# A change to a kernel

A Trainium2 kernel in raw Bass. Each change is traced through the code before it is run; then its result is given, and at the end why.

## The inputs

From the reference program:

~~~python
D_MODEL = 1024
BATCH = 1
SEQ = 256
DEPTH = 2
D_MIX = D_MODEL
S5_WIDTH = D_MIX // 2
S5_GROUP_CH = 16
S5_GROUPS = S5_WIDTH // S5_GROUP_CH
S5_STATE = 64
S5_CHUNK = 128
GLA_WIDTH = D_MIX - S5_WIDTH
GLA_HEADS = 4
GLA_DK = GLA_WIDTH // 2
GLA_HEAD_K = GLA_DK // GLA_HEADS
GLA_HEAD_V = GLA_WIDTH // GLA_HEADS
GLA_GATE_RANK = 16
GLA_GATE_TAU = 16.0
GLA_CHUNK = 64
IN_SPLITS = (S5_WIDTH, S5_WIDTH + GLA_DK, S5_WIDTH + 2 * GLA_DK, S5_WIDTH + 2 * GLA_DK + GLA_WIDTH, S5_WIDTH + 2 * GLA_DK + 2 * GLA_WIDTH)
IN_COLS = S5_WIDTH + 2 * GLA_DK + 2 * GLA_WIDTH + GLA_GATE_RANK
D_FF = 7 * D_MODEL // 2
N_EXPERTS = 8
TOP_K = 2
N_DENSE = (DEPTH + 1) // 2
N_MOE = DEPTH // 2
DN_ALPHA = (2.0 * DEPTH) ** 0.25
DN_BETA = (8.0 * DEPTH) ** -0.25
N_MOD = 6
MOD_STD = 0.1
LN_EPS = 1e-5
RMS_EPS = 1e-6
CHUNK = 64
Q_BLOCK = 128
N_MEM = 256
EPS = 1e-6
DA_HEADS = 4
DA_DIM = 64
DA_VDIM = 2 * DA_DIM
SB_HEADS = 4
SB_DIM = 64
MLA_HEADS = 4
MLA_NOPE = 64
MLA_ROPE = 32
MLA_V = 64
def setup_inputs(seed=0):
    out = dict(first_inputs(seed))
    for name, value in second_inputs(seed + 1).items():
        if name != "x":
            out[name + "_2"] = value
    return out
def setup_inputs(seed=0):
    import zlib
    import numpy as np
    out = dict(_drawn_inputs(seed))
    spreads = {}
    factors = {'mod_b': 2.893,
     's5_lam_re': 64.0,
     's5_lam_im': 40.216,
     's5_log_dt': 4.942,
     's5_b_re': 25.698,
     's5_b_im': 45.076,
     's5_c_re': 8.0,
     's5_c_im': 20.488,
     's5_b_glu': 8.0,
     'gla_b_alpha': 8.0,
     'gla_head_gain': 4.893,
     'moe_b_router': 3.514,
     'mix_norm_g_2': 3.693,
     'da_q_norm_g_2': 8.0,
     'da_k_norm_g_2': 8.0,
     'da_lambda_2': 2.681,
     'da_subln_g_2': 8.0,
     'sb_out_g_2': 8.0,
     'mla_cq_norm_g_2': 8.0,
     'mla_ckv_norm_g_2': 6.389,
     'mla_q_norm_g_2': 8.0,
     'mla_k_norm_g_2': 8.0,
     'mla_out_g_2': 8.0,
     'memx_norm_g_2': 8.0,
     'mem_norm_g_2': 8.0,
     'mem_q_norm_g_2': 8.0,
     'mem_k_norm_g_2': 8.0,
     'ffn_norm_g_2': 3.627}
    for name, (base, spread) in spreads.items():
        noise = np.random.default_rng([zlib.crc32(name.encode()), seed]).standard_normal(out[name].shape)
        drawn = base * np.exp(spread * noise) if base else spread * noise
        out[name] = jnp.asarray(drawn.astype(out[name].dtype))
    for name, factor in factors.items():
        out[name] = (out[name] * factor).astype(out[name].dtype)
    return out
~~~

## The kernel

This version passes the check below. Parts that the changes do not touch are left out, as marked.

~~~python
import math
import numpy as np
import concourse.bass as bass
from concourse import mybir
from contextlib import ExitStack
F32 = mybir.dt.float32
F32R = mybir.dt.float32r
ALU = mybir.AluOpType
ACT = mybir.ActivationFunctionType
AX = mybir.AxisListType
ADD, SUB, MUL, MAX, MIN = ALU.add, ALU.subtract, ALU.mult, ALU.max, ALU.min
D, F, L = 1024, 3584, 2
NE = 8
ALPHA = (2.0 * L) ** 0.25
INC1, INC2 = 2064, 2720
# ... lines 16 to 18 left out
AR_N = 14848
# ... lines 20 to 24 left out
K_ID, K_J, K_MASK = 0, 128, 256
# ... lines 26 to 32 left out
K_QM = K_UP + 128
K_HM = K_QM + 4
K_N = K_HM + 2
# ... lines 36 to 80 left out
    def then_inc(self, signal, step=None):
        assert self.told is None, (signal.name, step)
        dry = self.eng.e is None
        self.told = (signal, signal.count(step, dry))
        if not dry:
            self.raw.then_inc(signal.sem, signal.by)
        return self
class Engine:
# ... lines 89 to 96 left out
    def wait_ge(self, signal, count, step=None):
        if self.e is not None:
            self.wait(signal, signal.value(count, step))
# ... lines 100 to 128 left out
    def tt(self, o, a, b, op):
        return self.did(lambda: self.e.tensor_tensor(o, a, b, op))
    def ts(self, o, a, s1, s2, op0, op1=None):
        if s2 is None:
            return self.did(lambda: self.e.tensor_scalar(o, a, s1, None, op0))
        return self.did(lambda: self.e.tensor_scalar(o, a, s1, s2, op0, op1))
    def stt(self, o, a, s, b, op0, op1):
        return self.did(lambda: self.e.scalar_tensor_tensor(out=o, in0=a, scalar=s, in1=b, op0=op0, op1=op1))
# ... lines 137 to 142 left out
    def ms(self, o, val):
        return self.did(lambda: self.e.memset(o, val))
# ... lines 145 to 148 left out
    def act(self, o, a, f, bias=0.0, scale=1.0, acc=None):
        if acc is None:
            return self.did(lambda: self.e.activation(o, a, f, bias=bias, scale=scale))
        return self.did(lambda: self.e.activation(o, a, f, bias=bias, scale=scale, accum_out=acc))
class Tensor(Engine):
    ordered = False
    def mm(self, o, l, r, start, stop):
        return self.did(lambda: self.e.matmul(o, l, r, start=start, stop=stop))
# ... lines 157 to 160 left out
    def tr(self, o, a, perm):
        return self.did(lambda: self.e.transpose(o, a, perm))
class Load:
    def __init__(self, dst, src, slot, use):
        self.dst, self.src, self.slot, self.use = dst, src, slot, use
        self.parts, self.raw, self.before = [], None, None
class Part:
    def __init__(self, i, load, src, hi, lo, kk, k0, last):
        self.i, self.load, self.src, self.hi, self.lo, self.kk, self.k0, self.last = i, load, src, hi, lo, kk, k0, last
class Weights:
# ... lines 171 to 178 left out
    def plan(self, key, src, kt, n, raw=False):
# ... lines 180 to 224 left out
    def los(self, v, n):
        for p in self.parts[self.next_lo:self.next_lo + n]:
            v.wait_ge(self.hi, p.i + 1)
            v.tt(p.lo, p.src, p.hi.bitcast(F32), SUB).then_inc(self.lo)
        self.next_lo += n
def weave(order, **strands):
    for c in order:
        next(strands[c], None)
    for c in strands:
        assert next(strands[c], "end") == "end", (c, order)
def build(nc, w):
    ctx = ExitStack()
    with ctx:
# ... lines 238 to 243 left out
        KC = sb("KC", K_N)
# ... lines 245 to 248 left out
        with nc.sbuf_tensor("HF", [128, 4096], F32) as HF:
            pass
        HTR = sbr("HTR", 4096).rearrange("p (z n) -> p z n", z=2)
        with nc.sbuf_tensor("WF", [128, 2 * NCV * CV], F32) as WF:
            pass
        WH, WL = sbr("WH", NCV * CV), sbr("WL", NCV * CV)
        MOD = sb("MOD", 6144)
        ROWS = sb("ROWS", 3584)
        RG = sb("RG", RING * SLOT)
        PC = sb("PC", 384)[:, :].rearrange("p (n c) -> p n c", n=12)
        ST = sb("ST", 512)
        CB = sb("CB", 512)
        BLK = sb("BLK", 256)
        with nc.sbuf_tensor("AR", [128, AR_N], F32) as AR:
# ... lines 263 to 269 left out
        PS = ctx.enter_context(nc.psum_tensor("PS", [128, 8, 512], F32))
# ... lines 271 to 273 left out
        IDN = KC[:, K_ID:K_ID + 128]
# ... lines 275 to 278 left out
        def sm(a, n):
            return SMALL[:, a:a + n]
# ... lines 281 to 298 left out
        W = Weights(signal, "", RG, WH, WL)
# ... lines 300 to 361 left out
        hm_pe, hm_v, hm_a = signal("h_mod_pe"), signal("h_mod_v"), signal("h_mod_a")
# ... lines 363 to 375 left out
        def a_mod(a, l, n):
# ... lines 377 to 381 left out
            a.act(row, PS[0:1, 3, :], ACT.Copy).then_inc(mod_a)
# ... lines 383 to 392 left out
        def pe_cols(pe, k):
# ... lines 394 to 397 left out
            pe.tr(PS[:, 3, 0:m], ST[0:m, 384:512], KC[0:m, K_ID:K_ID + m]).then_inc(cols_pe)
        def v_cols(v, k):
            l, n0, n1, sent = COLS[k]
            a_, b_ = 48 * l + 4 * n0, 48 * l + 4 * n1
            v.wait_ge(cols_pe, k + 1)
            v.tt(MC[:, a_:b_], PS[:, 3, 0:b_ - a_], MB[:, a_:b_], ADD)
            c = 48 * l + 8 * (1 if n0 == 0 else 4)
            v.ts(MC[:, c:c + 8], MC[:, c:c + 8], 1.0, None, ADD).then_inc(cols_v)
        def a_gate(a, l, i, dst):
# ... lines 407 to 410 left out
            a.dma(dst, rowb(mrow[l, i * 1024:(i + 1) * 1024])).then_inc(gate_in)
            a.dma(ROWS[:, 2560:3584], rowb(w["mod_b"][l, i * 1024:(i + 1) * 1024])).then_inc(gate_in)
        def v_gate(v, l, i, dst):
            k = 2 * l + (i == 5)
            v.wait_ge(gate_in, 2 * k + 2)
            v.tt(dst, dst, ROWS[:, 2560:3584], ADD)
            v.ts(dst, dst, 1.0, None, ADD).then_inc(gate_v)
# ... lines 418 to 424 left out
        def v_h_mod(v, r, l, isc):
            def scaled(q):
# ... lines 427 to 431 left out
                x.then_inc(hm_v, f"t{q}")
            def low(q):
                v.wait_ge(hm_a, r, f"h{q}")
                v.tt(HT8[1][:, 2 * q:2 * q + 2, :], H[:, q % 2, 0:512].rearrange("p (k n) -> p k n", k=2),
                     HT8[0][:, 2 * q:2 * q + 2, :].bitcast(F32), SUB).then_inc(hm_v, f"l{q}")
# ... lines 437 to 444 left out
        def a_h_mod(a, r):
            for q in range(4):
# ... lines 447 to 453 stand in the diff
                i = first + j
                banks = (4, 5) if j % 2 == 0 else (6, 7)
                if j >= 2:
                    pe.wait_ge(proj_a, i - 1)
                    pe.wait_ge(proj_v, i - 1)
                for p in W.of[(*key, j)]:
                    pe.wait_ge(W.lo, p.i + 1)
                    for t in range(2):
                        for k in range(p.kk):
                            kk = p.k0 + k
                            ready(kk)
# ... lines 465 to 486 stand in the diff
            return a.act(ST[:, st + 64:st + 64 + n], ST[:, st:st + n], ACT.Sqrt)
        def v_rsqrt(v, dst, st, n):
            m, t = ST[:, st:st + n], ST[:, st + 64:st + 64 + n]
            v.rcp(dst, t)
            v.tt(t, dst, dst, MUL)
            v.tt(t, t, m, MUL)
            v.ts(t, t, -0.5, 1.5, MUL, ADD)
            return v.tt(dst, dst, t, MUL)
# ... lines 495 to 506 left out
        PR1 = AR[:, 0:4128].rearrange("p (t n) -> p t n", t=2)
# ... lines 508 to 523 left out
        def pe_gla(pe, l):
# ... lines 525 to 550 left out
            for i, (ch, c) in enumerate((ch, c) for ch in range(3) for c in range(2)):
# ... lines 552 to 554 left out
                pe.mm(PS[:, (2, 0)[i % 2], 0:256], KD[r0:r0 + 64, ch // 2, c * 128:(c + 1) * 128],
                      PR1[r0:r0 + 64, ch // 2, 1024 + c * 256:1280 + c * 256], True, True).then_inc(gla_pe, f"st{ch}{c}")
# ... lines 557 to 601 left out
        def v_gla(v, l):
# ... lines 603 to 636 left out
            for i, (ch, c) in enumerate((ch, c) for ch in range(3) for c in range(2)):
                v.wait_ge(gla_pe, l, f"st{ch}{c}")
                for hh in range(2):
                    p0 = hh * 64
                    src = PS[p0:p0 + 64, (2, 0)[i % 2], hh * 128:(hh + 1) * 128]
# ... lines 642 to 694 left out
        def a_gla(a, l):
# ... lines 696 to 700 left out
            a.act(qT, PS[:, 1, :].rearrange("p (c n) -> p c n", c=2), ACT.Copy, scale=0.125).then_inc(gla_a, "q")
# ... lines 702 to 707 left out
            a.act(sm(48, 8), bT.rearrange("p c (m s) -> p (c m) s", s=64)[:, :, 63], ACT.Exp).then_inc(gla_a, "ebl")
# ... lines 709 to 712 left out
            for c in range(2):
# ... lines 714 to 725 left out
                a.act(H[:, :, 512 + c * 256:768 + c * 256], two(PS[:, 0, :]), ACT.Copy).then_inc(gla_a, f"H{c}")
# ... lines 727 to 730 left out
            for t in range(2):
                a.act(GSC[:, t].rearrange("p h n -> p (h n)"), PR1[:, t, 1536:2048], ACT.Silu).then_inc(gla_a, f"silu{t}")
            yield
        def g_gla(g, l):
            for _ in range(6):
                yield
            for c in range(2):
# ... lines 738 to 746 left out
                yield
# ... lines 748 to 764 stand in the diff
        PO = [HF[0:63, (1024, 3072)[i]:(1024, 3072)[i] + 1024].rearrange("p (q s j h) -> p q s j h", q=2, j=4, s=4)
              for i in range(2)]
        Y2, W1 = COF.rearrange("p (q n) -> p q n", q=4), SIF.rearrange("p (q n) -> p q n", q=4)
        s5_pe, s5_v, s5_a = signal("s5_pe"), signal("s5_v"), signal("s5_a")
        sw_pe, sw_v, sw_a = signal("s5_weights_pe"), signal("s5_weights_v"), signal("s5_weights_a")
# ... lines 770 to 772 left out
        (P_TH, P_R, P_CR, P_CI, P_A1, P_B1, P_A2, P_B2, P_A3, P_B3, P_A4, P_B4) = range(12)
        AB = ((P_A1, P_B1), (P_A2, P_B2), (P_A3, P_B3), (P_A4, P_B4))
# ... lines 775 to 780 left out
        def four(b):
            return PS[:, b, :].rearrange("p (k n) -> p k n", k=4)
# ... lines 783 to 788 left out
        def v_s5_rows(v):
# ... lines 790 to 792 left out
            v.wait_ge(sw_a, 0, "dt")
            v.tt(v3(pr(2)), v3(pr(0)), dtb, MUL).then_inc(sw_v, "re")
            v.tt(v3(pr(3)), v3(pr(1)), dtb, MUL)
            v_angle(v, pr(8), pr(3), pr(9)).then_inc(sw_v, "ang")
# ... lines 797 to 802 left out
            v.wait_ge(sw_a, 0, "tanh")
# ... lines 804 to 809 left out
            v.wait_ge(sw_a, 0, "sin")
# ... lines 811 to 834 left out
            times(24, 25, (20, 21), (20, 21)).then_inc(sw_v, "rows")
            v.wait_ge(sw_pe, 0, "rows")
            v.cp(PC, PS[:, 1, 0:384].rearrange("p (n c) -> p n c", n=12)).then_inc(sw_v, "PC")
        def a_s5_rows_in(a):
            for dst, src in ((pr(0), w["s5_lam_re"].rearrange("l (j g) p -> (l j) (g p)", g=2)),
                             (pr(1), w["s5_lam_im"].rearrange("l (j g) p -> (l j) (g p)", g=2)),
                             (LDT, w["s5_log_dt"].rearrange("l (j g) -> (l j) g", g=2))):
                a.dma(dst, src).then_inc(s5_lam_in)
        def a_s5_rows(a):
            a.wait_ge(s5_lam_in, 3)
            a.act(LDT, LDT, ACT.Exp).then_inc(sw_a, "dt")
            a.wait_ge(sw_v, 0, "re")
            a.act(pr(4), pr(2), ACT.Tanh, scale=0.5).then_inc(sw_a, "tanh")
            a.wait_ge(sw_v, 0, "ang")
            a.act(pr(10), pr(8), ACT.Sin)
            a.act(pr(11), pr(8), ACT.Sin, scale=0.5).then_inc(sw_a, "sin")
        def pe_s5_rows(pe):
            pe.wait_ge(sw_v, 0, "rows")
# ... lines 853 to 871 stand in the diff
                    pe.wait_ge(sw_a if y[0] == "B" else sw_v, l, job(y))
                for q in range(4):
                    o = PS[:, b, q * 128:(q + 1) * 128]
                    if x[0] == "C":
                        pe.wait_ge(sw_v, l, "cx")
# ... lines 877 to 946 stand in the diff
                return PC[:, i, l * 16:(l + 1) * 16].rearrange("p (q j) -> p j q", j=4).unsqueeze(3).broadcast_to(
                    [128, 4, 4, 64])
            iota = KC[:, K_IOTA:K_IOTA + 64].unsqueeze(1).unsqueeze(1).broadcast_to([128, 4, 4, 64])
# ... lines 950 to 963 stand in the diff
                    for t in range(2):
                        x = pe.tr(PS[:, 4 + i, k * 256 + t * 128:k * 256 + t * 128 + 128],
                                  PR1[:, t, (2 * i + k) * 128:(2 * i + k + 1) * 128], IDN)
                x.then_inc(s5_pe, f"u{i}")
            yield
            pe.wait_ge(s5_v, l, "u0")
            pe.wait_ge(s5_a, l, "u1")
            pe.wait_ge(sw_a, l, "jobB31")
            for q in range(4):
                for z in range(2):
# ... lines 974 to 980 stand in the diff
            yield
# ... lines 982 to 996 stand in the diff
                b, o0 = 4 + q // 2, (q % 2) * 256
                if q == 0:
                    pe.wait_ge(s5_a, l, "P0")
                elif q == 2:
                    pe.wait_ge(s5_v, l, "P1")
                for d in range(4):
                    pe.mm(PS[:, b, o0 + 64 * d:o0 + 256], KW[:, d, q, :], uT(q)[:, 0:256 - 64 * d], d == 0, False)
# ... lines 1004 to 1007 left out
                if q % 2:
                    x.then_inc(s5_pe, f"y{q // 2}")
            yield
            yield
        def v_s5(v, l):
            v.wait_ge(s5_pe, l, "u0")
# ... lines 1014 to 1021 left out
            for j in range(4):
                v.wait_ge(s5_pe, l, f"v{j}")
# ... lines 1024 to 1036 left out
            v.tt(G1, G1, G3, SUB).then_inc(s5_v, "Hr")
            v.tt(G3, COF, G4, MUL)
            v.tt(G2, SIF, G2, MUL)
            v.tt(G3, G3, G2, ADD).then_inc(s5_v, "Hi")
            yield
            yield
            for q in (1, 3):
                v.wait_ge(s5_pe, l, f"P{q}")
# ... lines 1045 to 1053 left out
            for i in range(2):
                v.wait_ge(s5_a, l, f"g{i}")
                y = PS[:, 4 + i, :].rearrange("p (q n) -> p q n", q=2)
                v.stt(Y2[:, 2 * i:2 * i + 2, :], W1[:, 2 * i:2 * i + 2, :], 1.0, y, ADD, MUL).then_inc(s5_v, f"Y{i}")
        def a_s5(a, l):
            a.wait_ge(s5_pe, l, "u1")
            for k in range(2):
                x = a.act(uT(2 + k).rearrange("p (s c) -> p c s", s=4),
                          PS[:, 5, k * 256:(k + 1) * 256].rearrange("p (c s) -> p c s", s=4), ACT.Copy)
            x.then_inc(s5_a, "u1")
            yield
            a.wait_ge(sw_v, l + 1, "ang")
            a.act(COF, SIF, ACT.Abs)
            a.act(COF, COF, ACT.Sin, bias=COL[:, 0:1], scale=-1.0)
            a.act(SIF, SIF, ACT.Sin).then_inc(s5_a, "phases")
            yield
            yield
            yield
            yield
            yield
            for q in (0, 2):
                a.wait_ge(s5_pe, l, f"P{q}")
                a.act(PO[q // 2][:, 0].rearrange("p s j h -> p j s h"),
                      PS[0:63, 4 + q, :].rearrange("p (j s h) -> p j s h", j=4, s=4), ACT.Copy).then_inc(s5_a, f"P{q}")
            yield
            for i in range(2):
                a.wait_ge(s5_pe, l, f"y{i}")
                a.act(W1[:, 2 * i:2 * i + 2, :], PS[:, 4 + i, :].rearrange("p (q n) -> p q n", q=2), ACT.Square).then_inc(
                    s5_a, f"sq{i}")
            yield
            for i in range(2):
                a.wait_ge(s5_v, l, f"g{i}")
                a.act(W1[:, 2 * i:2 * i + 2, :], W1[:, 2 * i:2 * i + 2, :], ACT.Tanh,
                      scale=math.sqrt(2.0 / math.pi)).then_inc(s5_a, f"g{i}")
        def mods(l, chunk, cols, gate):
            for n in range(4, 12):
                chunk(l, n)
                yield
            cols(1 + 2 * l)
            yield
            if l == 0:
                for n in range(4):
                    chunk(1, n)
                    yield
                cols(2)
                yield
            gate(l, 2, GTM)
            yield
# ... lines 1102 to 1116 stand in the diff
                pass
        yT, yE, gE = hview(0, 4), tuple(HT8[z][:, 0:4, :] for z in range(2)), tuple(HT8[z][:, 4:8, :] for z in range(2))
        glu_pe, glu_v, glu_a = signal("glu_pe"), signal("glu_v"), signal("glu_a")
        def pe_transposes(pe, src, nb, banks, told, width=128, perm=IDN, rev=False, ready=None):
            for k0 in range(0, nb, 2):
                if ready is not None:
                    ready(k0)
                b = banks[k0 // 2]
                for k in range(min(2, nb - k0)):
                    for t in range(2):
                        c = (1 - t) if rev else t
                        x = pe.tr(PS[0:width, b, k * 256 + c * 128:k * 256 + c * 128 + 128],
                                  src[:, t, (k0 + k) * width:(k0 + k + 1) * width], perm)
                x.then_inc(*told(k0))
        def pair(b, k=2, width=128):
            return PS[0:width, b, 0:k * 256].rearrange("p (k n) -> p k n", k=k)
        def own_order(a):
# ... lines 1134 to 1140 stand in the diff
                pe.wait_ge(glu_v, l, "y")
                for o in range(4):
                    for k in range(p.kk):
                        kk = p.k0 + k
                        x = pe.mm3(PS[:, 4 + o, 0:256], p.h3[:, k, o * 128:(o + 1) * 128],
                                   p.l3[:, k, o * 128:(o + 1) * 128], yT[0][:, kk, :], yT[1][:, kk, :], kk == 0, kk == 3)
                x.then_inc(W.used)
            between()
            pe.wait_ge(glu_v, l, "g2")
            pe.wait_ge(glu_v, l, "e2")
            pe_matmul_out(pe, ("w_out", l), HT8, 8)
        def v_glu(v, l):
            W.los(v, 4)
            v.wait_ge(glu_a, l, "y")
            v.stt(yT[1], Y2, 0.5, yT[0].bitcast(F32), MUL, SUB).then_inc(glu_v, "y")
            for i, k0 in enumerate((0, 2)):
                v.wait_ge(glu_a, l, f"g{k0}")
                v.tt(gE[1][:, k0:k0 + 2, :], pair(i), gE[0][:, k0:k0 + 2, :].bitcast(F32), SUB).then_inc(glu_v, f"g{k0}")
            W.los(v, 2)
            for k0 in (0, 2):
                v.wait_ge(glu_a, l, f"t{k0}")
                v.stt(W1[:, k0:k0 + 2], W1[:, k0:k0 + 2], 1.0, Y2[:, k0:k0 + 2], ADD, MUL).then_inc(glu_v, f"z{k0}")
            for k0 in (0, 2):
                v.wait_ge(glu_a, l, f"e{k0}")
                for k in (k0, k0 + 1):
# ... lines 1166 to 1174 stand in the diff
            W.his(a, 2)
            a.wait_ge(W.used, W.of["glu", l][-1].i + 1)
            for k0 in (0, 2):
                for k in (k0, k0 + 1):
                    x = a.act(W1[:, k], PS[:, 4 + k, 0:256], ACT.Tanh, scale=0.5,
                              bias=sm(356 + 8 * l + k, 1))
                x.then_inc(glu_a, f"t{k0}")
            for k0 in (0, 2):
                a.wait_ge(glu_v, l, f"z{k0}")
                a.act(tokens(yE[0][:, k0:k0 + 2, :]), own_order(W1[:, k0:k0 + 2]), ACT.Copy, scale=0.25).then_inc(
                    glu_a, f"e{k0}")
# ... lines 1186 to 1197 left out
        def v_post_ln(v, r, gt, gain, bias, acc, between=nothing):
# ... lines 1199 to 1279 left out
        def v_ffn(v, up, down, nblk, r0, between=nothing):
# ... lines 1281 to 1333 left out
        def pe_second_in(pe):
            pe.wait_ge(gc_in, 5)
            pe.wait_ge(glu_v, 1, "z2")
            pe.tr(PS[:, 4, 0:64], CB[0:64, 256:384], KC[0:64, K_ID:K_ID + 64]).then_inc(rt_pe, "gains")
            pe.mm(PS[0:8, 5, 0:384], SMALL[0:32, 16:24], KC[0:32, K_OH:K_OH + 384], True, True).then_inc(rt_pe, "bias")
# ... lines 1339 to 1650 left out
        def pe_norm(pe, s_pe, s_v, r, xo, banks, ready=None):
# ... lines 1652 to 1695 left out
        def a_rows2(a, l):
            for at, n, name in ((R_DQ, 64, "da_q_norm_g"), (R_DK, 64, "da_k_norm_g"), (R_LP, 256, "da_lambda"),
# ... lines 1698 to 1700 left out
                src = g2(name, l)
# ... lines 1702 to 1783 left out
        def pe_diff(pe, l):
# ... lines 1785 to 1787 left out
            for z, part in ((0, "q"), (1, "k")):
                pe.wait_ge(da_v, l, part)
                pe_transposes(pe, PR2[:, :, z * 512:(z + 1) * 512], 4, ((0, 1), (2, 0))[z], lambda k0: (da_pe, f"t{part}{k0}"),
                              ready=(lambda k0: pe.wait_ge(da_v, l, "tq0") if k0 else None) if z else None)
# ... lines 1792 to 1925 left out
        def pe_stick(pe, l):
            yield
            def ready(i):
# ... lines 1929 to 2099 left out
        def pe_latent(pe, l):
# ... lines 2101 to 2119 left out
            for z, part in ((0, "q"), (1, "k")):
                pe.wait_ge(la_v, l, part)
                pe_transposes(pe, KQ[:, z], 4, ((5, 6), (7, 5))[z], lambda k0: (la_pe, f"t{part}{k0}"), width=96,
                              ready=(lambda k0: pe.wait_ge(la_v, l, "tq0") if k0 else None) if z else None)
# ... lines 2124 to 2272 left out
        FIRST = (0, 5, 10, 16)
        AHEAD1, AHEAD2 = (4, 4, 4, 1, 0), (4, 4, 4, 4, 2, 0)
        S5_BANKS = (0, 1, 2), (4, 5, 6, 7)
        def run(strand, pieces=100):
            for _ in range(pieces):
                next(strand, None)
# ... lines 2279 to 2282 left out
        def pe_program(pe):
# ... lines 2284 to 2289 left out
            pe.tr(PS[:, 0, 0:96], CB[0:96, 128:256], KC[0:96, K_ID:K_ID + 96]).then_inc(pro_pe)
            pe_cols(pe, 0)
# ... lines 2292 to 2308 stand in the diff
                    pe.wait_ge(ln_g, 2 * l, f"n{t}")
                pe_h_mod(pe, 2 * l + 1)
# ... lines 2311 to 2318 left out
            for l in range(L):
                pe.fence(ends)
                pe_norm(pe, nt_pe, nt_v, 3 * l, H, (4, 5, 6, 7))
                pe_project(pe, ("w_in2", l), INC2, FIRST[2 + l], lambda k: pe.wait_ge(nt_v, 3 * l, f"nl{k // 2}"))
# ... lines 2323 to 2336 left out
        def v_program(v):
            v.ms(COL[:, 0:1], math.pi / 2)
            v.ms(COL[:, 1:2], 1.0)
            v.wait_ge(c_in, 1)
            v.ts(sm(16, 8), CB[:, 0:8], -80.0, None, MAX, None).then_inc(silu_v, "clamped")
            v.wait_ge(silu_a, 1)
            v.ts(sm(16, 8), sm(16, 8), 1.0, None, ADD)
# ... lines 2344 to 2351 stand in the diff
            for l in range(L):
                v.fence(ends)
# ... lines 2354 to 2364 stand in the diff
                v_glu(v, l)
# ... lines 2366 to 2387 stand in the diff
                    v_moe(v, W, moe_pe, moe_v, moe_a, 0)
                    overflow(v, "v", lambda: (OW.los(v, 4), v_moe(v, OW, over_pe, over_v, over_a, 1)))
                    W.los(v, 4)
                v_post_ln(v, 2 * l + 1, GTF, ROWS[:, O_LMG:O_LMG + 1024], ROWS[:, O_LMB:O_LMB + 1024], ACC if l else None)
            v.fence(ends)
            for l in range(L):
# ... lines 2394 to 2402 left out
                W.los(v, 8)
# ... lines 2404 to 2408 left out
                v_norm_halves(v, nt_pe, nt_v, nt_a, 3 * l + 2, gcol(2, l))
                v_ffn(v, *ffn2(l)[1:], 8, 7 + 8 * l)
# ... lines 2411 to 2420 stand in the diff
            a_s5_rows(a)
            for n in range(4):
                a_mod(a, 0, n)
            a_cols(a, 0)
            for l in range(L):
                a.fence(ends)
                for dst, src in ((ROWS[:, O_HG:O_HG + 512], rowb(w["gla_head_gain"][l, :])),
# ... lines 2428 to 2430 left out
                                 (ST[0:16, 128:384], w["gla_w_alpha_up"][l, :, :])):
                    a.dma(dst, src).then_inc(rows_in)
# ... lines 2433 to 2458 stand in the diff
                a.dma(ROWS[:, O_LMG:O_LMG + 1024], rowb(w["ln_ffn_g"][l, :])).then_inc(rows_in)
                a.dma(ROWS[:, O_LMB:O_LMB + 1024], rowb(w["ln_ffn_b"][l, :])).then_inc(rows_in)
# ... lines 2461 to 2516 left out
        def sp_program(sp):
            sp.dma(CB[:, 0:8], w["c"].rearrange("o (k p) -> p (o k)", p=128)).then_inc(c_in)
# ... lines 2519 to 2536 left out
        def _(eng):
            pe_program(Tensor(eng, own["pe"], ENDS["pe"]))
        @block.vector
        def _(eng):
            v_program(Engine(eng, own["v"], ENDS["v"]))
        @block.scalar
        def _(eng):
            a_program(Engine(eng, own["a"], ENDS["a"]))
        @block.gpsimd
        def _(eng):
            g_program(Engine(eng, own["g"], ENDS["g"]))
        @block.sync
        def _(eng):
# ... lines 2550 to 2572 left out
~~~

## The check

Each version is built for the chip and then run in the instruction-level simulator with its race detector on. The run must end, and the outputs must be finite and agree with the reference within bounds. A version can fail by a data race, a semaphore race, a deadlock, NaN or inf, wrong values, a read of memory that it has not written, or a refusal by the build. The simulator fills memory that was never written with NaN and refuses most reads of bytes that still belong to an earlier tile.

## Change 1, to the kernel above

~~~diff
--- before.py
+++ after.py
@@ -447,7 +447,7 @@
                 a.wait_ge(hm_v, r, f"t{q}")
                 a.act(HT8[0][:, 2 * q:2 * q + 2, :], H[:, q % 2, 0:512].rearrange("p (k n) -> p k n", k=2),
                       ACT.Copy).then_inc(hm_a, f"h{q}")
-        def pe_project(pe, key, cols, first, ready):
+        def pe_project(pe, key, cols, first, ready, between=lambda j: None):
             ready(2)
             for j in range((cols + 511) // 512):
                 nb = min(512, cols - j * 512)
@@ -465,22 +465,23 @@
                             x = pe.mm3(PS[:, banks[t], 0:nb], HT8[0][:, kk, tok(t)], HT8[1][:, kk, tok(t)], p.h3[:, k, :],
                                        p.l3[:, k, :], kk == 0, kk == 7)
                     x.then_inc(W.used)
-        def a_project(a, key, cols, PR, ahead, between=lambda: None):
+                between(j)
+        def a_project(a, key, cols, PR, ahead, between=lambda j: None):
             for j in range((cols + 511) // 512):
                 nb = min(512, cols - j * 512)
                 parts = W.of[(*key, j)]
                 W.his(a, ahead[j])
                 a.wait_ge(W.used, parts[-1].i + 1)
                 a.act(PR[:, 0, j * 512:j * 512 + nb], PS[:, 4 if j % 2 == 0 else 6, 0:nb], ACT.Copy).then_inc(proj_a)
-                between()
-        def v_project(v, key, cols, PR, ahead, between=lambda: None):
+                between(j)
+        def v_project(v, key, cols, PR, ahead, between=lambda j: None):
             for j in range((cols + 511) // 512):
                 nb = min(512, cols - j * 512)
                 parts = W.of[(*key, j)]
                 W.los(v, ahead[j])
                 v.wait_ge(W.used, parts[-1].i + 1)
                 v.cp(PR[:, 1, j * 512:j * 512 + nb], PS[:, 5 if j % 2 == 0 else 7, 0:nb]).then_inc(proj_v)
-                between()
+                between(j)
         def v_root(v, st, src, scale, eps, n):
             return v.ts(ST[:, st:st + n], src, scale, eps, MUL, ADD)
         def a_root(a, st, n):
@@ -748,17 +749,19 @@
                 yield
             yield
             yield
-        BW = AR[:, 4128:8224].rearrange("p (k z q n) -> p k z q n", k=4, z=2, q=4)
-        CW_ = AR[:, 8224:12320].rearrange("p (z i s h) -> p z i s h", z=2, i=16, s=4)
-        BD = AR[:, 8224:12320].rearrange("p (k z i g h) -> p k z i g h", k=4, z=2, i=16, g=2)
+        HALF = AR[:, 4128:8224], AR[:, 8224:12320]
+        BW_ = [HALF[l].rearrange("p (k z q n) -> p k z q n", k=4, z=2, q=4) for l in range(L)]
+        CWS = [HALF[1 - l].rearrange("p (z i s h) -> p z i s h", z=2, i=16, s=4) for l in range(L)]
+        BDS = [HALF[1 - l].rearrange("p (k z i g h) -> p k z i g h", k=4, z=2, i=16, g=2) for l in range(L)]
         CO, SI = (AR[:, 12320 + i * 1024:13344 + i * 1024].rearrange("p (j q n) -> p j q n", j=4, q=4) for i in range(2))
         COF, SIF = AR[:, 12320:13344], AR[:, 13344:14368]
         CT = COF.rearrange("p (z n) -> p z n", z=2)
         CX = SIF.rearrange("p (z q g n) -> p z q g n", z=2, q=4, g=2)
         RT = MOD[:, 2048:3072].rearrange("p (j q n) -> p j q n", j=4, q=4)
-        CN = MOD[:, 2048:2560].rearrange("p (z q n) -> p z q n", z=2, q=4)
+        CNS = [a.rearrange("p (z q n) -> p z q n", z=2, q=4) for a in (MOD[:, 2048:2560], CB[:, :])]
         KW = MOD[:, 3072:5120].rearrange("p (d q n) -> p d q n", d=4, q=4)
-        XB = [MOD[:, 5120 + 512 * i:5632 + 512 * i].rearrange("p (z i h) -> p z i h", z=2, i=16) for i in range(2)]
+        XBS = [[(PR1[:, i, 0:512] if l else MOD[:, 5120 + 512 * i:5632 + 512 * i]).rearrange("p (z i h) -> p z i h", z=2, i=16)
+                for i in range(2)] for l in range(L)]
         XT = BLK[:, :].rearrange("p (i h) -> p i h", i=16)
         CTT = [MOD[:, 5120 + 512 * i:5632 + 512 * i].rearrange("p (i h) -> p i h", i=16) for i in range(2)]
         G1, G2, G3, G4 = (HF[:, i * 1024:(i + 1) * 1024] for i in range(4))
@@ -853,19 +856,22 @@
             for i, row in enumerate((27, 26, 16, 17, 19, 14, 20, 21, 22, 23, 24, 25)):
                 x = pe.tr(PS[:, 1, i * 32:(i + 1) * 32], pr(row), KC[0:32, K_ID:K_ID + 32])
             x.then_inc(sw_pe, "rows")
-        JOBS = [("C", z) for z in range(2)] + [x for k in range(4) for x in (("B", k, 0), ("B", k, 1), ("K", k))]
+        JOBS = [("B", k, z) for k in range(4) for z in range(2)] + [("C", z) for z in range(2)] + [("K", k) for k in range(4)]
         def job(x):
             return "job" + "".join(map(str, x))
         def a_s5_in(a, l):
-            for dst, src in ((XB[0][:, 0], w["s5_b_re"][l].rearrange("(j g) p h -> (g p) j h", g=2)),
-                             (XB[0][:, 1], w["s5_b_im"][l].rearrange("(j g) p h -> (g p) j h", g=2)),
-                             (CN[:, 0], w["s5_c_re"][l].rearrange("(k g) h p -> (g h) k p", k=4)),
-                             (CN[:, 1], w["s5_c_im"][l].rearrange("(k g) h p -> (g h) k p", k=4)),
+            if l:
+                a.wait_ge(s5_pe, 0, "u1")
+            for dst, src in ((XBS[l][0][:, 0], w["s5_b_re"][l].rearrange("(j g) p h -> (g p) j h", g=2)),
+                             (XBS[l][0][:, 1], w["s5_b_im"][l].rearrange("(j g) p h -> (g p) j h", g=2)),
+                             (CNS[l][:, 0], w["s5_c_re"][l].rearrange("(k g) h p -> (g h) k p", k=4)),
+                             (CNS[l][:, 1], w["s5_c_im"][l].rearrange("(k g) h p -> (g h) k p", k=4)),
                              (sm(352 + 8 * l, 4), w["s5_d"][l, :].rearrange("(q p) -> p q", p=128)),
                              (sm(356 + 8 * l, 4), w["s5_b_glu"][l, :].rearrange("(q p) -> p q", p=128))):
                 a.dma(dst, src).then_inc(s5_bc_in)
-        def pe_s5_weights(pe, l, banks):
-            for i, x in enumerate(JOBS):
+        def pe_s5_jobs(pe, l, banks, jobs):
+            for x in jobs:
+                i = JOBS.index(x)
                 b = banks[i % len(banks)]
                 if i >= len(banks):
                     y = JOBS[i - len(banks)]
@@ -877,70 +883,71 @@
                         m = pe.tr(o, CX[:, x[1], q].rearrange("p g n -> p (g n)"), IDN)
                     elif x[0] == "B":
                         pe.wait_ge(sw_v, l, f"bd{x[1]}")
-                        m = pe.tr(o, BD[:, x[1], x[2], 4 * q:4 * q + 4].rearrange("p i g h -> p (i g h)"), IDN)
+                        m = pe.tr(o, BDS[l][:, x[1], x[2], 4 * q:4 * q + 4].rearrange("p i g h -> p (i g h)"), IDN)
                     else:
                         pe.wait_ge(sw_v, l, "jobC1")
                         for z in range(2):
-                            m = pe.mm(o, BD[:, x[1], z, 4 * q:4 * q + 4].rearrange("p i g h -> p (i g h)"),
+                            m = pe.mm(o, BDS[l][:, x[1], z, 4 * q:4 * q + 4].rearrange("p i g h -> p (i g h)"),
                                       CT[:, z, q * 128:(q + 1) * 128], z == 0, z == 1)
                 m.then_inc(sw_pe, job(x))
-                yield
-        def v_s5_weights(v, l, banks):
-            def col(i, n):
-                return PC[:, i, l * 16:(l + 1) * 16].unsqueeze(2).broadcast_to([128, 16, n])
-            def expand(k, x):
-                hm = KC[:, K_HM:K_HM + 2].unsqueeze(1).unsqueeze(3).broadcast_to([128, 16, 2, 16])
-                for z in range(2):
-                    y = v.tt(BD[:, k, z], x[:, z].unsqueeze(2).broadcast_to([128, 16, 2, 16]), hm, MUL)
-                y.then_inc(sw_v, f"bd{k}")
-            def evict(i):
-                x = JOBS[i]
-                b = banks[i % len(banks)]
-                v.wait_ge(sw_pe, l, job(x))
+        def a_s5_jobs(a, l, banks, jobs):
+            for x in jobs:
+                if x[0] == "B":
+                    a.wait_ge(sw_pe, l, job(x))
+                    a.act(BW_[l][:, x[1], x[2]], four(banks[JOBS.index(x) % len(banks)]), ACT.Copy).then_inc(sw_a, job(x))
+        def v_s5_jobs(v, l, banks, jobs):
+            for x in jobs:
+                b = banks[JOBS.index(x) % len(banks)]
                 if x[0] == "C":
+                    v.wait_ge(sw_pe, l, job(x))
                     v.ts(CT[:, x[1]], PS[:, b, :], 1.0 if x[1] == 0 else -1.0, None, MUL).then_inc(sw_v, job(x))
-                else:
+                elif x[0] == "K":
+                    v.wait_ge(sw_pe, l, job(x))
                     qm = KC[:, K_QM:K_QM + 4].unsqueeze(1).unsqueeze(3).broadcast_to([128, 4, 4, 32])
                     v.tt(KW[:, x[1]].rearrange("p q (j h) -> p q j h", j=4),
                          four(b).rearrange("p q (j h) -> p q j h", j=4), qm, MUL).then_inc(sw_v, job(x))
+                    if x[1] == 3:
+                        v.ts(sm(356 + 8 * l, 4), sm(356 + 8 * l, 4), 0.5, None, MUL)
+                        for q in range(4):
+                            v.stt(KW[:, 0, q, :], IDN, sm(352 + 8 * l + q, 1), KW[:, 0, q, :], MUL, ADD)
+        def col(l, i, n):
+            return PC[:, i, l * 16:(l + 1) * 16].unsqueeze(2).broadcast_to([128, 16, n])
+        def v_s5_in(v, l):
             v.wait_ge(s5_bc_in, 6 * (l + 1))
+            if l:
+                for j in range(4):
+                    v.wait_ge(s5_pe, 0, f"v{j}")
+            src = XBS[l][0]
+            for k in range(4):
+                dst = XBS[l][(k + 1) % 2]
+                a_, b_ = (P_CR, P_CI) if k == 0 else AB[0]
+                v.tt(dst[:, 0], src[:, 0], col(l, a_, 16), MUL)
+                v.tt(XT, src[:, 1], col(l, b_, 16), MUL)
+                v.tt(dst[:, 0], dst[:, 0], XT, SUB)
+                v.tt(dst[:, 1], src[:, 1], col(l, a_, 16), MUL)
+                v.tt(XT, src[:, 0], col(l, b_, 16), MUL)
+                v.tt(dst[:, 1], dst[:, 1], XT, ADD)
+                hm = KC[:, K_HM:K_HM + 2].unsqueeze(1).unsqueeze(3).broadcast_to([128, 16, 2, 16])
+                for z in range(2):
+                    y = v.tt(BDS[l][:, k, z], dst[:, z].unsqueeze(2).broadcast_to([128, 16, 2, 16]), hm, MUL)
+                y.then_inc(sw_v, f"bd{k}")
+                src = dst
+                yield
+        def v_s5_cx(v, l):
             for z in range(2):
-                x = v.tt(CX[:, z], CN[:, z].unsqueeze(2).broadcast_to([128, 4, 2, 64]),
+                x = v.tt(CX[:, z], CNS[l][:, z].unsqueeze(2).broadcast_to([128, 4, 2, 64]),
                          KC[:, K_GM:K_GM + 2].unsqueeze(1).unsqueeze(3).broadcast_to([128, 4, 2, 64]), MUL)
             x.then_inc(sw_v, "cx")
-            src = XB[0]
-            for k in range(4):
-                dst = XB[(k + 1) % 2]
-                a_, b_ = (P_CR, P_CI) if k == 0 else AB[0]
-                v.tt(dst[:, 0], src[:, 0], col(a_, 16), MUL)
-                v.tt(XT, src[:, 1], col(b_, 16), MUL)
-                v.tt(dst[:, 0], dst[:, 0], XT, SUB)
-                v.tt(dst[:, 1], src[:, 1], col(a_, 16), MUL)
-                v.tt(XT, src[:, 0], col(b_, 16), MUL)
-                v.tt(dst[:, 1], dst[:, 1], XT, ADD)
-                expand(k, dst)
-                src = dst
-                yield
-            evict(0)
-            evict(1)
-            evict(4)
-            evict(7)
-            yield
-            evict(10)
-            evict(13)
-            v.ts(sm(356 + 8 * l, 4), sm(356 + 8 * l, 4), 0.5, None, MUL)
-            for q in range(4):
-                v.stt(KW[:, 0, q, :], IDN, sm(352 + 8 * l + q, 1), KW[:, 0, q, :], MUL, ADD)
-            yield
+        def v_s5_out(v, l):
             ct = [CT[:, z].rearrange("p (i h) -> p i h", i=16) for z in range(2)]
             for s in range(4):
                 a_, b_ = AB[s]
-                v.tt(CTT[0], ct[0], col(a_, 32), MUL)
-                v.tt(CTT[1], ct[1], col(b_, 32), MUL)
-                v.tt(CW_[:, 0, :, s, :], CTT[0], CTT[1], ADD)
-                v.tt(CTT[0], ct[1], col(a_, 32), MUL)
-                v.tt(CTT[1], ct[0], col(b_, 32), MUL)
-                v.tt(CW_[:, 1, :, s, :], CTT[0], CTT[1], SUB)
+                v.tt(CTT[0], ct[0], col(l, a_, 32), MUL)
+                v.tt(CTT[1], ct[1], col(l, b_, 32), MUL)
+                v.tt(CWS[l][:, 0, :, s, :], CTT[0], CTT[1], ADD)
+                v.tt(CTT[0], ct[1], col(l, a_, 32), MUL)
+                v.tt(CTT[1], ct[0], col(l, b_, 32), MUL)
+                v.tt(CWS[l][:, 1, :, s, :], CTT[0], CTT[1], SUB)
                 if s % 2:
                     yield
             def byjq(i):
@@ -950,14 +957,7 @@
             v.tt(SI, iota, byjq(P_TH), MUL)
             v_angle(v, SIF, SIF, COF).then_inc(sw_v, "ang")
             v.cp(RT, byjq(P_R))
-            v.ms(RT[:, :, :, 0:1], 0.0)
-        def a_s5_weights(a, l, banks):
-            for i, x in enumerate(JOBS):
-                if x[0] == "B":
-                    a.wait_ge(sw_pe, l, job(x))
-                    a.act(BW[:, x[1], x[2]], four(banks[i % len(banks)]), ACT.Copy).then_inc(sw_a, job(x))
-                    if x[2]:
-                        yield
+            v.ms(RT[:, :, :, 0:1], 0.0).then_inc(sw_v, "decay")
         def pe_s5(pe, l):
             for i in range(2):
                 for k in range(2):
@@ -974,7 +974,7 @@
                     for s in range(4):
                         for j in range(4):
                             r = slice(32 * j, 32 * j + 32)
-                            x = pe.mm(PS[:, 4 + j, (2 * q + z) * 64:(2 * q + z + 1) * 64], BW[r, 3 - s, z, q, :],
+                            x = pe.mm(PS[:, 4 + j, (2 * q + z) * 64:(2 * q + z + 1) * 64], BW_[l][r, 3 - s, z, q, :],
                                       uT(q)[r, s * 64:(s + 1) * 64], s == 0, s == 3)
                             if (q, z, s) == (3, 1, 3):
                                 x.then_inc(s5_pe, f"v{j}")
@@ -982,15 +982,16 @@
             yield
             yield
             yield
+            pe.wait_ge(sw_v, l, "decay")
             pe.wait_ge(s5_v, l, "Hr")
             for q in range(4):
                 for j in range(4):
                     i = 4 * q + j
                     hs = slice((4 * j + q) * 64, (4 * j + q) * 64 + 63)
                     o = PS[0:63, 4 + q, j * 128:(j + 1) * 128]
-                    pe.mm(o, G1[:, hs], CW_[:, 0, i].rearrange("p s h -> p (s h)"), True, False)
+                    pe.mm(o, G1[:, hs], CWS[l][:, 0, i].rearrange("p s h -> p (s h)"), True, False)
                     pe.wait_ge(s5_v, l, "Hi")
-                    x = pe.mm(o, G3[:, hs], CW_[:, 1, i].rearrange("p s h -> p (s h)"), False, True)
+                    x = pe.mm(o, G3[:, hs], CWS[l][:, 1, i].rearrange("p s h -> p (s h)"), False, True)
                 x.then_inc(s5_pe, f"P{q}")
             yield
             for q in range(4):
@@ -1102,15 +1103,20 @@
             gate(l, 5, GTF)
         def nothing(*_):
             return None
+        def once(what):
+            what()
+            yield
         ORDERS = ("sgm" * 9 + "gm" * 7 + "g", "sgm" * 9 + "gm" * 2 + "g" * 6)
         def pe_mixers(pe, l):
             weave(ORDERS[l], s=pe_s5(pe, l), g=pe_gla(pe, l),
                   m=mods(l, lambda *x: pe_mod(pe, *x), lambda k: pe_cols(pe, k), nothing))
         def v_mixers(v, l):
-            weave(ORDERS[l], s=v_s5(v, l), g=v_gla(v, l),
-                  m=mods(l, nothing, lambda k: v_cols(v, k), lambda *x: v_gate(v, *x)))
+            weave(ORDERS[l][:30] + "bbbbb" + ORDERS[l][30:], s=v_s5(v, l), g=v_gla(v, l),
+                  m=mods(l, nothing, lambda k: v_cols(v, k), lambda *x: v_gate(v, *x)),
+                  b=v_s5_in(v, 1) if l == 0 else iter(()))
         def a_mixers(a, l):
-            weave(ORDERS[l], s=a_s5(a, l), g=a_gla(a, l),
+            weave(ORDERS[l][:30] + "b" + ORDERS[l][30:], s=a_s5(a, l), g=a_gla(a, l),
+                  b=iter(()) if l else once(lambda: a_s5_in(a, 1)),
                   m=mods(l, lambda *x: a_mod(a, *x), lambda k: a_cols(a, k), lambda *x: a_gate(a, *x)))
         def g_mixers(g, l):
             for _ in g_gla(g, l):
@@ -1134,7 +1140,8 @@
             return a.rearrange("p k (s c) -> p k c s", s=4)
         def tokens(a):
             return a.rearrange("p k (c s) -> p k c s", s=4)
-        def pe_glu(pe, l, between):
+        def pe_glu(pe, l, first, between):
+            first()
             pe_transposes(pe, H[:, :, 512:1024], 4, (0, 1), lambda k0: (glu_pe, f"g{k0}"))
             for p in W.of["glu", l]:
                 pe.wait_ge(W.lo, p.i + 1)
@@ -1166,9 +1173,10 @@
                     x = v.stt(yE[1][:, k, :].rearrange("p (c s) -> p c s", s=4), W1[:, k].rearrange("p (s c) -> p c s", s=4), 0.25,
                               yE[0][:, k, :].bitcast(F32).rearrange("p (c s) -> p c s", s=4), MUL, SUB)
                 x.then_inc(glu_v, f"e{k0}")
-        def a_glu(a, l):
+        def a_glu(a, l, first):
             a.act(yT[0], Y2, ACT.Copy, scale=0.5).then_inc(glu_a, "y")
             W.his(a, 4)
+            first()
             for i, k0 in enumerate((0, 2)):
                 a.wait_ge(glu_pe, l, f"g{k0}")
                 a.act(gE[0][:, k0:k0 + 2, :], pair(i), ACT.Copy).then_inc(glu_a, f"g{k0}")
@@ -2292,17 +2300,16 @@
             for l in range(L):
                 pe.fence(ends)
                 pe_h_mod(pe, 2 * l)
-                if l == 0:
-                    run(pe_s5_weights(pe, 0, S5_BANKS[0]))
-                pe_project(pe, ("w_in", l), INC1, FIRST[l], lambda k: pe.wait_ge(hm_v, 2 * l, f"l{k // 2}"))
+                pe_project(pe, ("w_in", l), INC1, FIRST[l], lambda k: pe.wait_ge(hm_v, 2 * l, f"l{k // 2}"),
+                           lambda j: None if l else pe_s5_jobs(pe, 0, S5_BANKS[0], JOBS[3 * j:3 * j + 3]))
                 pe.fence(ends)
                 pe_mixers(pe, l)
                 pe.fence(ends)
-                pe_glu(pe, l, lambda: pe_second_in(pe) if l else None)
+                pe_glu(pe, l, lambda: None if l else pe_s5_jobs(pe, 1, S5_BANKS[1], JOBS[:8]),
+                       lambda: pe_second_in(pe) if l else None)
                 if l == 0:
-                    run(pe_s5_weights(pe, 1, S5_BANKS[1]))
+                    pe_s5_jobs(pe, 1, S5_BANKS[1], JOBS[8:])
                 if l == 0:
-                    pe.wait_ge(sw_a, 1, "jobB31")
                     pe.wait_ge(sw_v, 1, "jobK3")
                 for t in range(2):
                     pe.wait_ge(ln_v, 2 * l, f"f{t}")
@@ -2344,8 +2351,8 @@
             v.rcp(sm(16, 8), sm(16, 8))
             v.tt(sm(24, 8), CB[:, 0:8], sm(16, 8), MUL).then_inc(silu_v, "c")
             v_s5_rows(v)
-            s5w = v_s5_weights(v, 0, S5_BANKS[0])
-            run(s5w, 4)
+            run(v_s5_in(v, 0))
+            v_s5_cx(v, 0)
             v.wait_ge(pro_pe, 1)
             v.cp(MB, PS[:, 0, 0:96])
             v_cols(v, 0)
@@ -2354,11 +2361,10 @@
                 if l == 0:
                     W.los(v, 4)
                 v_h_mod(v, 2 * l, l, 1)
+                v_project(v, ("w_in", l), INC1, PR1, AHEAD1,
+                          lambda j: None if l else v_s5_jobs(v, 0, S5_BANKS[0], JOBS[3 * j:3 * j + 3]))
                 if l == 0:
-                    run(s5w, 2)
-                v_project(v, ("w_in", l), INC1, PR1, AHEAD1, lambda: run(s5w, 1) if l == 0 else None)
-                if l == 0:
-                    run(s5w)
+                    run(v_s5_out(v, 0))
                 v.fence(ends)
                 v_mixers(v, l)
                 v.fence(ends)
@@ -2366,22 +2372,16 @@
                 if l:
                     v_second_in(v)
                 if l == 0:
-                    s5w = v_s5_weights(v, 1, S5_BANKS[1])
-                    for _ in range(4):
-                        W.los(v, 2)
-                        run(s5w, 1)
-                else:
-                    W.los(v, 8)
+                    v_s5_cx(v, 1)
+                W.los(v, 8)
                 v.wait_ge(W.used, W.of["w_out", l, 1][-1].i + 1)
                 v_post_ln(v, 2 * l, GTM, ROWS[:, O_LMG:O_LMG + 1024], ROWS[:, O_LMB:O_LMB + 1024], None,
-                          lambda: run(s5w, 1) if l == 0 else None)
-                if l == 0:
-                    run(s5w, 1)
+                          lambda: None if l else v_s5_jobs(v, 1, S5_BANKS[1], JOBS[8:]))
                 v_h_mod(v, 2 * l + 1, l, 4)
                 v.fence(ends)
                 if l == 0:
+                    s5w = v_s5_out(v, 1)
                     v_ffn(v, *ffn1()[1:], 7, 0, lambda: run(s5w, 1))
-                    run(s5w)
                     v.wait_ge(W.used, W.of["down", 6][-1].i + 1)
                 else:
                     v_router(v)
@@ -2411,10 +2411,10 @@
                 v_add(v, W.of["ff2", l, 7][-1])
             v.done()
         def a_program(a):
+            a_s5_rows_in(a)
             a.dma(KC[:, :], w["consts"]).then_inc(first_in)
             a.dma(CB[0:96, 128:256], w["mod_b"].rearrange("l (j p) -> (l j) p", p=128)).then_inc(first_in)
             a.dma(X, w["x"].rearrange("o (t p) n -> p (o t) n", p=128)).then_inc(first_in)
-            a_s5_rows_in(a)
             a_s5_in(a, 0)
             a.wait_ge(silu_v, 0, "clamped")
             a.act(sm(16, 8), sm(16, 8), ACT.Exp, scale=-1.0).then_inc(silu_a)
@@ -2433,26 +2433,18 @@
                 if l == 0:
                     W.his(a, 4)
                 a_h_mod(a, 2 * l)
-                if l == 0:
-                    run(a_s5_weights(a, 0, S5_BANKS[0]))
-                a_project(a, ("w_in", l), INC1, PR1, AHEAD1)
+                a_project(a, ("w_in", l), INC1, PR1, AHEAD1,
+                          lambda j: None if l else a_s5_jobs(a, 0, S5_BANKS[0], JOBS[3 * j:3 * j + 3]))
                 a.fence(ends)
                 a_mixers(a, l)
                 a.fence(ends)
                 if l:
                     a_second_in(a)
-                else:
-                    a_s5_in(a, 1)
-                a_glu(a, l)
+                a_glu(a, l, lambda: None if l else a_s5_jobs(a, 1, S5_BANKS[1], JOBS[:8]))
                 if l:
                     a_second_out(a)
                 W.his(a, 8)
-                if l == 0:
-                    s5w = a_s5_weights(a, 1, S5_BANKS[1])
-                    run(s5w, 2)
                 a_post_ln(a, 2 * l)
-                if l == 0:
-                    run(s5w)
                 for t in range(2):
                     a.wait_ge(ln_v, 2 * l, f"f{t}")
                     a.wait_ge(ln_g, 2 * l, f"n{t}")
~~~

### Trace

1. The hunks in the diff's order.
- `pe_project`, `a_project`, `v_project`: a `between(j)` callback after each column block.
- Views: `HALF` (AR 4128:8224 and 8224:12320), `BW_[l]` on half l, `CWS[l]` and `BDS[l]` on half 1-l. `CNS[1]` is CB. `XBS[1]` is PR1[:, i, 0:512].
- `JOBS`: now eight B jobs, two C, four K, 14 in all. `a_s5_in` gains a wait on `s5_pe` "u1".
- `pe_s5_weights`, `v_s5_weights`, `a_s5_weights` split into job lists, `v_s5_in`, `v_s5_cx`, `v_s5_out`. New step "decay".
- `pe_s5`: indexed views and a wait on "decay".
- Mixers: strand `b` at position 30 for layer 0, on V (five turns) and ACT (one turn).
- `pe_glu`, `a_glu`: `first()`, carrying layer 1's `JOBS[:8]` in banks 4 to 7.
- Programs: calls moved. The PE wait for `jobB31` of layer 1 is dropped; `a_s5_rows_in` goes first.

2. Layer 0 jobs, banks (0, 1, 2). `JOBS[3 * j:3 * j + 3]` gives j=0: 0,1,2; j=2: 6,7,8; j=4: 12,13. All 14 are covered. Job 3 (B,1,1) goes to bank 0 and waits `sw_a` for job 0. Job 8 (C,0), bank 2, waits `sw_a` for job 5. Job 11 (K,1), bank 2, waits `sw_v` for C0. Job 13, bank 1, waits `sw_v` for job 10. The projection uses banks 4 to 7, so the two do not meet. "bd" and "cx" come from V before its layer loop, and each eviction that PE waits for needs only blocks and jobs that PE has already issued, so no cycle forms.

3. Does `v_s5_out(v, 0)` overwrite BD too early? CWS[0] and BDS[0] are both half 1. V waits `jobK3` in the j=4 callback before `v_s5_out`, and the K matmuls are BD's last readers. TensorE matmuls complete in order, so all BD reads are over. "decay" is incremented after the last write to RT, and `pe_s5` waits for it before reading CWS[0]. Closed.

4. Layer 1 inputs during layer 0's mixers. ACT's `a.wait_ge(s5_pe, 0, "u1")` precedes the DMA into PR1[:, 0, 0:512]. "u1" is the last PE transpose of those columns, and "u0" is earlier on the same engine. V waits `s5_bc_in` at 12, so its writes to PR1[:, 1, 0:512] also follow those reads. The GLA columns shown start at 1024 and 1536; the omitted GLA scratch views cannot be checked. CB's prologue readers are behind the layer fence.

5. BDS[1] is half 0, which is BW_[0]. V waits `v0` to `v3` of layer 0, which are the last BW reads for each j. BD is then free to be written. `v_s5_in` has four yields, and five turns finish it; `once` has one yield, and weave's final `next` finds its end. The ACT turn at position 30 issues the DMAs that V's turn at the same position waits for. No cycle is visible.

6. Next, `pe_glu` for layer 0. `first()` runs jobs 0 to 7, all B, with banks (4, 5, 6, 7). Jobs 0, 1, 2, 3 fill 4, 5, 6, 7. Job 4 (B,2,0) waits `sw_a` for job 0 and fills bank 4; job 5 waits for job 1 and fills bank 5; job 6 waits for job 2 and fills bank 6; job 7 (B,3,1) waits for job 3 and fills bank 7. When PE leaves `first()` it has waited only for the evictions of jobs 0 to 3. The readers of jobs 4 to 7 are `a.act(BW_[l]..., four(banks[...]), ACT.Copy)`, four full-bank ACT reads.

7. What does PE do after that? `pe_transposes` writes banks 0 and 1 with no `ready`. Then the GLU loop runs `pe.wait_ge(W.lo, p.i + 1)` and `pe.wait_ge(glu_v, l, "y")`, and `mm3` writes `PS[:, 4 + o, 0:256]`, banks 4 to 7, the same bytes as jobs 4 to 7. Does either wait imply those evictions?

8. The "y" wait. V increments `glu_v` "y" after `W.los(v, 4)` and `glu_a` "y". ACT increments `glu_a` "y" with its first instruction in `a_glu`, ahead of `W.his(a, 4)` and ahead of `first()`. It carries no information about jobs 4 to 7.

9. The `W.lo` wait. The counts for `w_in` are 4 ahead plus AHEAD1's 4+4+4+1+0, 17 in all, which fits four parts for each of four 512-column blocks (kk = 2) and one for the 16-column tail. The conversions before GLU therefore end with `w_in`. GLU is 4 k-tiles by 512 columns, which at that size is two parts, and `w_out` is eight. ACT's 4 + 2 + 8 = 14 is these ten plus four ahead for the FFN. Both GLU parts are then in `W.his(a, 4)`, issued before `first()`, and in V's first `los(v, 4)`. Even taken as four parts they would lie in that group. This wait does not cover the evictions either.

10. Could some other wait close it? The next ACT signals after the jobs are `g0` and `g2`; PE waits for `glu_v` "g2" only after the GLU matmuls and `between()`. Job 8 waits for job 4's `sw_a`, but that is in the `JOBS[8:]` call after `pe_glu` returns. The fence lies before `pe_glu`. Removing the old `jobB31` wait is not the cause, since it too stood later. So PE's first GLU matmul into bank 4 and ACT's read of job 4 from bank 4 are unordered, and likewise banks 5 to 7. The Trainium skill's PSUM page says a TensorE write and a ScalarE read in one bank and quadrant must be kept apart by a semaphore, and that the hardware does not arbitrate. PE has 16 transposes between, while ACT has up to four 512-column reads left, so an actual overlap or overwrite is also plausible.

11. Remaining places. `v_s5_cx(v, 1)` writes CX over W1 after V has waited for `e0` and `e2`, ACT's last reads of W1. `JOBS[8:]` writes bank 4 after PE's "e2" wait, which follows the tanh reads. C jobs write CT over Y2 after `z2` and the yT reads. `v_s5_out(v, 1)` writes half 0 after V has waited for `jobK3`. ACT writes BW_[1] in half 1 after the mixer fence, past the P matmuls. These close.

12. Weighing. The ordering gap of steps 6 to 10 exists on every schedule: four ACT evictions of banks 4 to 7 against GLU matmuls into the same banks. No deadlock or build refusal is seen before it. Wrong values in BW_[1] could follow, but the race detector should report the unordered PSUM access first. The forecast is a data race.

Verdict before the run: it fails with a data race (chance of passing: 6 in 100).

### Result

The version failed with a data race.

~~~text
PsumBankConflict: PSUM bank conflict (core 0): PE WRITE(PS) and the earlier Activation READ(PS) both use PSUM bank 4, partitions 0-31, and nothing orders them: the earlier instruction is Activation instruction #146 and engine PE is only synchronized with Activation instructions through #145.
Prior Instruction I-28726 : ACT Activation wait:S[s5_weights_a]>=15 out=[dt.float32@AR_set+10272:[[14848, 128], [1, 512]]] in=[dt.float32@PS_set+2048:[[4096, 128], [1, 512]], 0, 1, 0] func=ActivationFunctionType.Copy  update:S[s5_weights_a]++1
Current Instruction I-1028 :  PE Matmult wait:S[glu_v]>=1 out=[dt.float32@PS_set+2048:[[4096, 128], [1, 256]]] in=[dt.float32r@HTR_set:[[4096, 128], [1, 256]], dt.float32r@WH_set+1024:[[4096, 128], [1, 128]]] start_tensor_calc=True stop_tensor_calc=False tile_size=(128, 128) tile_position=(0, 0) 
~~~

## Trying a fix

Steps 6 to 10 found this. The PE write waits only for `glu_v` at 1, layer 0's "y". The ACT read of bank 4 stores to AR 10272, `BW_[1]` at k=2, z=0: job `("B", 2, 0)`. #145, which PE knows, is job 3's eviction; #146 is job 4's.

~~~diff
--- before.py
+++ after.py
@@ -1144,4 +1144,6 @@
             first()
             pe_transposes(pe, H[:, :, 512:1024], 4, (0, 1), lambda k0: (glu_pe, f"g{k0}"))
+            if l == 0:
+                pe.wait_ge(sw_a, 1, "jobB31")
             for p in W.of["glu", l]:
                 pe.wait_ge(W.lo, p.i + 1)
~~~

`jobB31` is the last of the eight ACT evictions, so its count covers jobs 4 to 7 in banks 4 to 7 before any GLU matmul. ACT reaches it waiting only for weight parts and for jobs that PE has already issued, so no cycle forms. The wait needs no new increment. The remaining risk is a fault hidden behind this one: the new uses of CB and PR1 beside left-out GLA code, or the callback in the left-out `v_post_ln`. Chance of passing: 84 in 100.

The patched version passed the check.

The run confirms that the race is gone and that no other fault shows in the simulator; the patched version was not run on a chip. The patch cures the fault and keeps the moved jobs. It gives up overlap of the early GLU matmuls with the evictions of jobs 5 to 7. The one wait on the reported matmul is for `glu_v`, but in PE's stream `pe.wait_ge(W.lo, p.i + 1)` stands before it as well. That ACT waits "only for weight parts" rests on the left-out `W.his`.

## Why change 1 failed

The rule that decides the case is in the Trainium skill's PSUM page: a TensorE write and a ScalarE read of one bank and quadrant need a semaphore between them. A chip does not arbitrate; an overlap there brings a collision error and wrong data. Before the change layer 1's jobs ran only after `pe_glu` had returned, so no eviction of theirs could be pending at the GLU matmuls, and `jobB31` was awaited after them.

The trace in hindsight. Steps 6, 8 and 9 decided it, and the cause is the reported one. Step 10 is false in "16 transposes between": four blocks by two `t` give 8. Step 7 is false in "the same bytes as jobs 4 to 7": the GLU matmuls write columns 0:256, half of the 512 that each eviction reads. Neither changes the finding. Step 9 inferred the part counts while `Weights.plan` is left out. Step 4 left the GLA scratch unchecked, and step 11 did not see the banks of `pe_matmul_out`. The patched version, which adds only the wait, passed, so with that wait none of these leaves a fault that the check reports.

To carry over. When PSUM jobs rotating over n banks are moved in front of other matmuls in the same banks, check that each of those matmuls is ordered after the last eviction of the bank it writes, by its own wait or through another one. The rotation itself never waits for the last n evictions.
